# A change to a kernel

A Trainium2 kernel in raw Bass. Each change is traced through the code before it is run; then its result is given, and at the end why.

## The inputs

From the reference program:

~~~python
D_MODEL = 1024
BATCH = 1
SEQ = 512
DEPTH = 1
CHUNK = 64
N_PREV_CHUNKS = 8
BAND_CHUNKS = N_PREV_CHUNKS + 1
N_HEADS = 16
HEAD_DIM = 64
D_ATTN = N_HEADS * HEAD_DIM
D_CONV = D_MODEL
CONV_WIDTH = 3
MAX_REL = 256
D_FF = 4 * D_MODEL
N_BRANCHES = 2
EPS = 1e-6
NEG_INF = -1e30
DEPTH_2 = 2
F32 = jnp.float32
N_MIXERS = 4
GRID_W = 64
MEM_LEN = 256
NORM_EPS = 1e-6
ATT_HEADS = 16
ATT_KV_HEADS = 4
ATT_HEAD_DIM = D_MODEL // ATT_HEADS
ATT_Q_W = ATT_HEADS * ATT_HEAD_DIM
ATT_KV_W = ATT_KV_HEADS * ATT_HEAD_DIM
ROPE_THETA = 10000.0
WINDOW = 128
ATT_BLOCK = 128
NA_ROWS_MAX = 8
NA_COLS = 16
NA_QCOLS = 16
NA_KCOLS = NA_QCOLS + NA_COLS
X_HEADS = 4
X_HEAD_DIM = 128
X_W = X_HEADS * X_HEAD_DIM
HG_KEY_DIM = 128
HG_HEADS = D_MODEL // HG_KEY_DIM
HG_VAL_DIM = D_MODEL // HG_HEADS
HG_W = HG_HEADS * HG_KEY_DIM
HG_CHUNK = 16
SSM_INNER = 2 * D_MODEL
SSM_HEAD_DIM = 64
SSM_HEADS = SSM_INNER // SSM_HEAD_DIM
SSM_GROUPS = 8
SSM_HEADS_PER_GROUP = SSM_HEADS // SSM_GROUPS
def setup_inputs(seed=0):
    out = dict(first_inputs(seed))
    for name, value in second_inputs(seed + 1).items():
        if name != "x":
            out[name + "_2"] = value
    return out
def setup_inputs(seed=0):
    import zlib
    import numpy as np
    out = dict(_drawn_inputs(seed))
    spreads = {}
    factors = {'q_norm_g': 8.0,
     'k_norm_g': 8.0,
     'conv_b': 4.901,
     'b_gate': 8.0,
     'mem_norm_g_2': 4.602,
     'a_sink_2': 8.0,
     'b_lb_logits_2': 60.632,
     'ffn_conv_b_2': 4.283,
     'b_norm_g_2': 8.0}
    for name, (base, spread) in spreads.items():
        noise = np.random.default_rng([zlib.crc32(name.encode()), seed]).standard_normal(out[name].shape)
        drawn = base * np.exp(spread * noise) if base else spread * noise
        out[name] = jnp.asarray(drawn.astype(out[name].dtype))
    for name, factor in factors.items():
        out[name] = (out[name] * factor).astype(out[name].dtype)
    return out
~~~

## The kernel

This version passes the check below. Parts that the changes do not touch are left out, as marked.

~~~python
import itertools
from contextlib import ExitStack
import numpy as np
import concourse.bass as bass
from concourse import mybir
F32 = mybir.dt.float32
F32R = mybir.dt.float32r
ALU = mybir.AluOpType
ACT = mybir.ActivationFunctionType
P = 128
T = 512
D = 1024
DT = D // P
BLOCKS = T // P
# ... lines 15 to 17 left out
RING = 6
SLOT_TILES = 8
BANKS = 4
# ... lines 21 to 24 left out
P_BUFS = 2 * (LOOK + 1)
# ... lines 26 to 28 left out
X_HEADS = 4
FF2 = 2816 // P
HG_HEADS, HG_CHUNK = 8, 16
CHUNKS = T // HG_CHUNK
# ... lines 33 to 69 left out
        self.name, self.cbs, self.kt = name, cbs, kt
        self.first_slot, self.first_cb, self.prev = first_slot, first_cb, prev
        self.slots = cbs * kt // SLOT_TILES
        self.lead = name in LEAD
# ... lines 74 to 80 left out
def place_accumulators(stages, names):
    last, turn = {}, 0
    for name in names:
        st = stages[name]
        st.banks, st.before = [], []
# ... lines 86 to 93 left out
class Order:
    def __init__(self, eng, own):
        self.eng, self.own, self.count, self.last = eng, own, {}, None
    def wait(self):
        if self.last is not None:
            self.eng.wait_ge(*self.last)
    def __call__(self, ins, sem=None):
        sem = self.own if sem is None else sem
        ins.then_inc(sem, 1)
        self.count[sem] = self.count.get(sem, 0) + 1
        self.last = (sem, self.count[sem])
# ... lines 105 to 109 left out
        self.first, self.tiles, self.second = first, tiles, second
    def __getitem__(self, index):
        _, k, cols = index
        return self.first[:, k, cols] if k < self.tiles else self.second[:, k - self.tiles, cols]
class Unit:
    def __init__(self, q, k, width, bias, scale, sink, v, out_part, out_cols, last, dst, heads_bias=None):
        self.q, self.k, self.width, self.bias, self.scale, self.sink = q, k, width, bias, scale, sink
        self.v, self.out_part, self.out_cols, self.last, self.dst = v, out_part, out_cols, last, dst
        self.heads_bias = heads_bias
def build(nc, stream, x_in, mem_in, consts_in, rope_in, params_in, masks_in, ext_in, out):
# ... lines 120 to 122 left out
    for name, cbs, kt in STAGES:
# ... lines 124 to 129 left out
    with ExitStack() as ctx:
        def sem(name):
            return ctx.enter_context(nc.semaphore(name))
        KB = 1024
# ... lines 134 to 136 left out
        w_raw = sb("w_raw", [RING, D], 0)
        w_lo = sb("w_lo", [RING, SLOT_TILES, P], 0, F32R)
        w_hi = sb("w_hi", [RING, SLOT_TILES, P], 24 * KB, F32R)
        x_res = sb("x_res", [DT, T], 48 * KB)
        h_hi = sb("h_hi", [DT, T], 64 * KB, F32R)
        h_lo = sb("h_lo", [DT, T], 80 * KB, F32R)
# ... lines 143 to 148 left out
        small = {}
        for name, n in [("zero", 1), ("k_g8", 1), ("half_gate_b", 16), ("lower", 16), ("one_less", 16), ("less_one", 16), ("eps_d", 1), ("eps_q", 1),
# ... lines 151 to 158 left out
        rope = sb("rope", [2, T], at)
        ffn_tmp = sb("ffn_tmp", [2, T], at)
        at += 4 * KB
        rstd_in = sb("rstd_in", [T], at)
        at += 2 * KB
        arena = at
        assert base + arena + 96 * KB <= nc.sbuf_usable_end, (base + arena + 96 * KB, nc.sbuf_usable_end)
# ... lines 166 to 171 stand in the diff
        qk = ar("qk", [2 * DT, T], 0)
        v_tok1 = ar("v_tok1", [BLOCKS, D], 32)
        o_all = ar("o_all", [DT, T], 0)
        o_lo1 = ar("o_lo1", [DT, T], 0, F32R)
        o_hi1 = ar("o_hi1", [DT, T], 32, F32R)
        y_conv = ar("y_conv", [DT, T], 48)
        y_lo = ar("y_lo", [DT, T], 48, F32R)
# ... lines 179 to 189 left out
        up_hi, up_lo = Joined(x0_hi, 1, h_hi[:, 1:, :]), Joined(x0_lo, 1, h_lo[:, 1:, :])
# ... lines 191 to 194 left out
        o_lo2 = ar("o_lo2", [12, T], 0, F32R)
# ... lines 196 to 204 left out
        hid_hi = ar("hid_hi", [FF2, T], 0, F32R)
        hid_lo = ar("hid_lo", [FF2, T], 44, F32R)
# ... lines 207 to 222 left out
        def const(name, n=P):
            c = CONST_COLS[name]
            return consts[:, c:c + n]
# ... lines 226 to 228 left out
        acc = [ctx.enter_context(nc.psum_tensor(f"acc{i}", [P, T], F32)) for i in range(BANKS)]
        ps_s = [ctx.enter_context(nc.psum_tensor(f"ps_s{i}", [P, T], F32)) for i in range(2)]
        ps_t = ctx.enter_context(nc.psum_tensor("ps_t", [P, T], F32))
        ps_o = ctx.enter_context(nc.psum_tensor("ps_o", [P, T], F32))
# ... lines 233 to 238 left out
        loaded = [sem(f"loaded{i}") for i in range(RING)]
# ... lines 240 to 242 left out
        split_made = sem("split_made")
        slot_done = sem("slot_done")
# ... lines 245 to 247 left out
        banks = [*acc, *ps_s, ps_o]
# ... lines 249 to 252 left out
        h_ready = sem("h_ready")
        x_hi_made = sem("x_hi_made")
# ... lines 255 to 261 left out
        o_ready = sem("o_ready")
        y_ready = sem("y_ready")
        m_ready = sem("m_ready")
        u_ready = sem("u_ready")
        hid_ready = sem("hid_ready")
        x_ready = sem("x_ready")
        sq_ready = sem("sq_ready")
# ... lines 269 to 274 stand in the diff
        hid_made = sem("hid_made")
        hid_hi_made = sem("hid_hi_made")
# ... lines 277 to 283 stand in the diff
        vt_done = sem("vt_done")
        v_ready = sem("v_ready")
        rope_rot = sem("rope_rot")
        rope_done = sem("rope_done")
        s_ready = sem("s_ready")
        s_used = sem("s_used")
        p_ready = sem("p_ready")
# ... lines 291 to 324 left out
        for pair in range(HEADS // 2):
            for t, parity in itertools.product(range(BLOCKS), range(2)):
                h, off = 2 * pair + parity, HEAD_DIM * parity
                cols, last = slice(t * P, (t + 1) * P), parity == 1 and t == BLOCKS - 1
# ... lines 329 to 341 left out
        for layer in range(2):
            for h in range(X_HEADS):
                for t in range(BLOCKS):
                    units_x[layer].append(Unit(
# ... lines 346 to 348 left out
                        dst=o2[:, h + (0 if layer else DT), :]))
# ... lines 350 to 375 left out
        def _(sp):
            sp.dma_start(w_raw[:, 0, :], stream[0]).then_inc(loaded[0], 16)
            for i, part in enumerate(map(slice, X_CUTS[:-1], X_CUTS[1:])):
                sp.dma_start(x_res[:, part, :], x_in[:, part, :]).then_inc(x_loaded[i], 16)
# ... lines 380 to 384 left out
            with sp.Fori(1, n_slots // RING, 1) as it:
                for s in range(RING):
                    sp.wait_ge(slot_done, it * RING + (s + 1 - RING))
                    sp.dma_start(w_raw[:, s, :], stream[bass.ds(it * RING + s, 1)].rearrange("a p n -> p (a n)"))\
                        .then_inc(loaded[s], 16)
            for i in range(0, DT, 2):
                sp.wait_ge(x_ready, 3 * DT + i + 2)
                sp.dma_start(out[:, i:i + 2, :], x_res[:, i:i + 2, :]).then_inc(stored, 16)
            sp.wait_ge(stored, 16 * DT // 2)
        @block.gpsimd
        def _(pool):
            def split(slot):
                s = slot % RING
                pool.wait_ge(loaded[s], 16 * (slot // RING + 1))
# ... lines 399 to 403 left out
                nc.gpsimd.tensor_tensor(lo, raw, f32(hi), ALU.subtract).then_inc(split_made, 1)
            nc.gpsimd.memset(small["zero"][:], 0.0).then_inc(zero_made, 1)
# ... lines 406 to 416 left out
        def _(pe):
            n = {"sq": 0, "y": 0, "rms": 0, "v": 0, "unit": 0, "o": 0, "copied": 0, "h": 0, "x": 0}
            t_free = []
            def out_free():
                if n["copied"]:
                    pe.wait_ge(o_copied, n["copied"])
                if n["o"]:
                    pe.wait_ge(o_taken, n["o"])
# ... lines 425 to 428 left out
            def three_passes(st, ps, s, t, x_hi, x_lo, k, cols):
                hi, lo = w_hi[:, s, t, :], w_lo[:, s, t, :]
                nc.tensor.matmul(ps, hi, x_hi[:, k, 0:cols], start=(k == 0), stop=False)
                nc.tensor.matmul(ps, hi, x_lo[:, k, 0:cols], start=False, stop=False)
                mm = nc.tensor.matmul(ps, lo, x_hi[:, k, 0:cols], start=False, stop=(k == st.kt - 1))
                if t == SLOT_TILES - 1:
                    mm.then_inc(slot_done, 1)
            def bank_free(st, c):
                if st.before[c] is not None:
                    before, i = st.before[c]
                    pe.wait_ge(before.free, i + 1)
                elif st.name == "conv":
                    pe.wait_ge(stages["v1"].free, c + 1)
                elif c == BANKS:
                    pe.wait_ge(s_used, n["unit"])
                    out_free()
            def products(st, c, x_hi, x_lo, ready=None):
                bank_free(st, c)
                for k in range(st.kt):
                    tile = c * st.kt + k
                    if tile % SLOT_TILES == 0:
                        pe.wait_ge(split_made, st.first_slot + tile // SLOT_TILES + 1)
                    if ready is not None:
                        ready(k)
                    three_passes(st, banks[st.banks[c]][:], (st.first_slot + tile // SLOT_TILES) % RING,
                                 tile % SLOT_TILES, x_hi, x_lo, k, T)
            def lead_step(st, k, x_hi, x_lo, cols=T):
                for c in range(BANKS):
                    tile = k * BANKS + c
                    if k == 0:
                        bank_free(st, c)
                    if tile % SLOT_TILES == 0:
# ... lines 461 to 470 stand in the diff
                for tile in range(first, end):
                    c, k = divmod(tile, st.kt)
                    if k == 0:
                        bank_free(st, c)
                    if tile % SLOT_TILES == 0:
                        pe.wait_ge(split_made, st.first_slot + tile // SLOT_TILES + 1)
                    three_passes(st, banks[st.banks[c]][:, 0:cols], (st.first_slot + tile // SLOT_TILES) % RING,
                                 tile % SLOT_TILES, x_hi, x_lo, k, cols)
            def block_at(st, c, x_hi, x_lo):
                block_tiles(st, c * st.kt, (c + 1) * st.kt, x_hi, x_lo)
            def looped(st, body, x_hi, x_lo, ready=None, then=None):
                if st.lead:
                    lead(st, x_hi, x_lo, ready, then)
                else:
                    for j in range(body):
                        products(st, j, x_hi, x_lo, ready if j == 0 else None)
                for c in range(body, st.cbs):
                    block_at(st, c, x_hi, x_lo)
            def waits_for(sem_, first):
                return lambda k: pe.wait_ge(sem_, first + k + 1)
            def sum_square(i, tiles, ones, cols=T, sq=square):
                if i == 0:
                    n["rms"] += 1
                    take_t(rms_ready, n["rms"])
                pe.wait_ge(sq_ready, n["sq"] + 1)
                nc.tensor.matmul(ps_t[:, 0:cols], ones, sq[:, n["sq"] % sq.shape[1], 0:cols],
                                 start=(i == 0), stop=(i == tiles - 1)).then_inc(sq_used, 1)
                n["sq"] += 1
            def input_norm(k):
                for i in [k] if k < 5 else range(5, DT) if k == 5 else []:
                    sum_square(i, DT, const("ones"))
            def summed_norm():
# ... lines 503 to 509 stand in the diff
                    summed_norm()
            def transpose_v(st, c, src, blocks=BLOCKS):
                n["v"] += 1
                take_t(v_ready, n["v"])
                pe.wait_ge(st.free, c + 1)
                for b in range(blocks):
                    mm = nc.tensor.transpose(ps_t[:, b * P:(b + 1) * P], src[:, b * P:(b + 1) * P], const("ident"))
                mm.then_inc(vt_done, 1)
            def rotate(st, i):
                take_t(rope_done, i + 1)
                pe.wait_ge(st.free, i + 1)
                src = q_win[:, i, :] if i < DT else k_win[:, i - DT, :]
                nc.tensor.matmul(ps_t[:], const("rot"), src, start=True, stop=True).then_inc(rope_rot, 1)
            def scores(units, j):
# ... lines 524 to 529 left out
                for b in range(blocks):
                    cols = slice(b * P, (b + 1) * P)
                    for i, u in enumerate(pair):
                        mm = nc.tensor.matmul(ps_s[i][:, cols], u.q, u.k[:, cols], start=True, stop=True)
                        if b == blocks - 1:
                            mm.then_inc(s_ready, 1)
            def attention(units, p, p_t, also, begun=0):
                u0 = n["unit"]
                def turn(i):
# ... lines 539 to 541 left out
                    src = p[:, (u0 + i) % P_BUFS, :]
                    for b in range(u.width // P):
                        mm = nc.tensor.transpose(ps_t[:, b * P:(b + 1) * P], src[:, b * P:(b + 1) * P], const("ident"))
                    mm.then_inc(pt_made, 1)
                def weigh(j):
# ... lines 547 to 553 left out
                    for b, i in order if rows < P else sorted(order, key=lambda at: at[1]):
                        u = pair[i]
                        mm = nc.tensor.matmul(ps_o[u.out_part:u.out_part + rows, u.out_cols[0]:u.out_cols[1]], u.v[b],
                                              p_t[:, (u0 + 2 * j + i) % 2, b * P:(b + 1) * P],
                                              start=(b == 0), stop=(b == blocks - 1))
                        if b == blocks - 1:
                            mm.then_inc(pv_done, 1)
# ... lines 561 to 574 left out
            def tokens(g, x_hi, x_lo, ready, then):
                st = stages[TOKENS[g]]
                for s in range(st.slots):
                    slot = st.first_slot + s
                    pe.wait_ge(split_made, slot + 1)
                    for b in range(BLOCKS):
# ... lines 581 to 583 left out
                        for half in range(2):
# ... lines 585 to 592 left out
                            mm = nc.tensor.matmul(out_, x_hi[:, k, cols], lo, start=False, stop=(k == st.kt - 1))
                        if b == BLOCKS - 1:
                            mm.then_inc(slot_done, 1)
                        elif s == st.slots - 1:
                            mm.then_inc(tok_made, 1)
                        then(s * BLOCKS + b)
            def first_sums(at):
# ... lines 600 to 603 left out
                if at == 13:
                    take_t(rms_tok_made, 1)
                    pe.wait_ge(rms_ready, 1)
                    for b in range(BLOCKS):
                        mm = nc.tensor.transpose(ps_t[:, b * P:(b + 1) * P], rms[:, b * P:(b + 1) * P], const("ident"))
                    mm.then_inc(rms_turned, 1)
            def turn_tokens(g, at):
                if at in (2, 4, 6, 8):
# ... lines 612 to 615 left out
                    for c in range(BANKS):
                        cols = slice(c * P, (c + 1) * P)
                        mm = nc.tensor.transpose(ps_t[:, cols], qk_tok[:, i % 2, cols], const("ident"))
                    mm.then_inc(qk_turned, 1)
# ... lines 620 to 624 left out
            tokens(0, h_hi, h_lo, waits_for(h_ready, 0), first_sums)
            n["h"] += DT
            for g in range(1, 5):
                tokens(g, h_hi, h_lo, None, lambda at, g=g: turn_tokens(g - 1, at))
            tokens(5, h_hi, h_lo, None, first_scores)
            conv_st = stages["conv"]
            attention(units1, probs, probs_t, {
                i: [lambda i=i: block_tiles(conv_st, CONV_TILES * i, CONV_TILES * (i + 1), h_hi, h_lo)] for i in range(len(units1))}, LOOK)
            looped(stages["gate"], 4, h_hi, h_lo)
            st = stages["proj"]
            for c in range(st.cbs):
                if c % 2 == 0:
                    products(st, c, o_hi1, o_lo1, ready=waits_for(o_ready, 0) if c == 0 else None)
                else:
                    products(st, c, y_hi, y_lo, ready=waits_for(y_ready, 0) if c == 1 else None)
            looped(stages["out"], 4, h_hi, h_lo, ready=waits_for(m_ready, 0))
            for half in range(2):
# ... lines 642 to 679 stand in the diff
            plan = lagged(XQ_FIRST, BANKS, 10)
            for c in range(BANKS, XQ_FIRST):
                block_at(st, c, h_hi, h_lo)
                for i in plan[c]:
                    rotate(st, i)
                if 11 <= c <= 12:
                    transpose_v(st, c - 1, v_feat[:, (c - 1) % 2, :])
            pe.wait_ge(rope_ready, 10)
            mem_st = stages["memkv"]
            def mem_sums():
                for i in range(DT):
                    sum_square(i, DT, const("ones"), MEM, mem)
            def mem_lead(k):
                pe.wait_ge(h_ready, 3 * DT + k + 1)
                lead_step(mem_st, k, h_hi, h_lo, MEM)
            also = {i: [] for i in range(len(units_win) + len(units_x[0]))}
            first_xq, end_xq = XQ_FIRST * DT, st.cbs * DT
            for i, a in enumerate(range(first_xq, end_xq, XQ_TILES)):
                also[i].append(lambda a=a: block_tiles(st, a, min(a + XQ_TILES, end_xq), h_hi, h_lo))
# ... lines 699 to 701 left out
            for c in range(BANKS, mem_st.cbs):
                if c % 8 >= 4:
                    also[mem_turn(c) + 1].append(lambda c=c: transpose_v(mem_st, c, normed[:, c % 2, :], MEM // P))
            for i in range(MEM_UNITS):
                first, end = BANKS * DT + mem_cut[i], BANKS * DT + mem_cut[i + 1]
                also[MEM_FIRST + i].append(lambda first=first, end=end: block_tiles(mem_st, first, end, h_hi, h_lo, MEM))
            def mem_ready():
                pe.wait_ge(stages["a_in"].free, stages["a_in"].cbs)
                pe.wait_ge(mem_st.free, mem_st.cbs)
            also[X_FIRST - 2 * LOOK - 1].append(mem_ready)
            out_st = stages["a_out"]
            def out_lead(k):
                pe.wait_ge(o_ready, DT + k + 1)
                lead_step(out_st, k, o_hi2, o_lo2)
            for k, turn_ in enumerate(A_OUT_TURNS):
                also[X_FIRST + turn_].append(lambda k=k: out_lead(k))
            n["h"] += DT
            attention(units_win + units_x[0], probs2, probs2_t, also)
            st = out_st
            for k in range(len(A_OUT_TURNS), st.kt):
                out_lead(k)
# ... lines 723 to 729 stand in the diff
                    first = (X_HEADS + 5 * h) * DT
                    block_tiles(st, first + HEAD_TILES[j], first + HEAD_TILES[j + 1], h_hi, h_lo)
                else:
                    out_lead(2 * j)
                    out_lead(2 * j + 1)
            def out_lead(k):
                pe.wait_ge(o_ready, DT + 12 + k + 1)
                lead_step(stages["b_out"], k, o_hi3, o_lo2)
            first = X_HEADS * DT
            block_tiles(st, first, first + B_IN_TILES, h_hi, h_lo)
            pe.wait_ge(st.free, X_HEADS)
            attention(units_x[1], probs2, probs2_t, {
                i: [lambda a=a: block_tiles(st, first + a, first + min(a + B_IN_TILES, 5 * DT), h_hi, h_lo)]
                for i, a in enumerate(range(B_IN_TILES, 5 * DT, B_IN_TILES))})
            def head_scores(h, part):
                pe.wait_ge(hg_k[min(part, 1)], h + 1)
                qd, key, rest = (hg_qd_f, hg_qd_b), (hg_grow_f, hg_grow_b), hg_in[h % 2][:, 2:4, :]
                def own(d, bank, at):
                    for b in range(BLOCKS):
                        mm = nc.tensor.matmul(bank[:, at + b * P:at + (b + 1) * P], key[d][:, b * P:(b + 1) * P],
                                              qd[d][:, b * P:(b + 1) * P], start=True, stop=True)
                    return mm
                def level(d, i, bank, at):
                    half = HG_CHUNK << i
                    for b in range(BLOCKS):
# ... lines 755 to 760 left out
                        mm = nc.tensor.matmul(bank[:, at + b * P // 2:at + (b + 1) * P // 2], k_, q_, start=True, stop=True)
                    return mm
                if part == 0:
# ... lines 764 to 769 left out
                    mm = level(0, 1, ps_s[1], T // 2)
                else:
                    pe.wait_ge(hg_s, 3 * h + part)
                    if part == 1:
# ... lines 774 to 776 left out
                        mm = level(1, 1, ps_s[1], T // 2)
                    else:
                        mm = own(1, ps_s[0], 0)
                mm.then_inc(hg_st, 1)
            def head_keys(h, d):
                take_t(hg_ke, 2 * h + d + 1)
                for b in range(BLOCKS):
                    mm = nc.tensor.transpose(ps_t[:, b * P:(b + 1) * P], hg_block_k[d][:, b * P:(b + 1) * P], const("ident"))
                mm.then_inc(hg_ket, 1)
            def head_updates(h, d):
# ... lines 787 to 790 left out
                for b in range(BLOCKS - 1):
                    src = b + d
                    mm = nc.tensor.matmul(bank[:, b * P:(b + 1) * P], [hg_ke_f, hg_ke_b][d][:, src, :], hg_v[:, src, :],
                                          start=True, stop=True)
                mm.then_inc(hg_u, 1)
            def head_sum(h):
                take_t(hg_log, h + 1)
                pe.wait_ge(sq_ready, n["sq"] + 1)
                nc.tensor.matmul(ps_t[:], const("ones"), ffn_tmp[:, 0, :], start=True, stop=True).then_inc(sq_used, 1)
                n["sq"] += 1
            def head_out(h):
                pe.wait_ge(hg_chain, h + 1)
                out_free()
                for b in range(BLOCKS):
# ... lines 805 to 810 left out
                    for i, (left, right) in enumerate(parts):
                        mm = nc.tensor.matmul(ps_o[:, cols], left, right, start=(i == 0), stop=(i == len(parts) - 1))
                mm.then_inc(hg_o, 1)
# ... lines 814 to 847 left out
        def _(act):
            n = {"sq": 0, "y": 0, "rms": 0, "unit": 0, "rstd": 0, "x": 0, "next": 0}
            def squared(src, cols=T, sq=square):
                bufs = sq.shape[1]
                if n["sq"] >= bufs:
                    act.wait_ge(sq_used, n["sq"] - bufs + 1)
                nc.scalar.activation(sq[:, n["sq"] % bufs, 0:cols], src, ACT.Square).then_inc(sq_ready, 1)
                n["sq"] += 1
            def post_norm(st, sq=square):
                for i in range(DT):
# ... lines 858 to 864 stand in the diff
                    else:
                        act.wait_ge(slot_done, st.made(i))
                        src = banks[st.banks[i]][:]
                    nc.scalar.activation(sq[:, i % 2, :], src, ACT.Square).then_inc(y_sq, 1)
                n["y"] += 1
                root(n["y"], 1.0 / D, small["eps_d"][:], BLOCKS, summed=y_sum)
            def root(sums, scale, eps, cols=T, dst=rms, summed=sq_used):
                act.wait_ge(summed, sums)
                if n["rms"]:
                    act.wait_ge(rms_used, n["rms"])
                nc.scalar.activation(dst[:, 0:cols], ps_t[:, 0:cols], ACT.Sqrt, scale=scale, bias=eps).then_inc(rms_ready, 1)
# ... lines 876 to 885 stand in the diff
            def attention(units, p, p_t, also, between=None):
                u0 = n["unit"]
                def exps(i):
                    if i >= len(units):
                        return
                    u, b = units[i], (u0 + i) % P_BUFS
# ... lines 892 to 895 left out
                    if u.sink is not None:
                        nc.scalar.activation(small["sink_exp"][:, b:b + 1], u.sink[0], ACT.Exp,
                                             bias=small["neg_max"][:, b:b + 1]).then_inc(sink_ready, 1)
                    if u.last:
                        load_bias(i + 1)
                        load_bias(i + 2)
                def take(i):
# ... lines 903 to 906 left out
                    nc.scalar.activation(p_t[:, b, 0:u.width], ps_t[:, 0:u.width], ACT.Copy).then_inc(pt_ready, 1)
                def load_bias(i):
                    if i >= len(units) or units[i].heads_bias is None or not units[i].heads_bias[1]:
# ... lines 910 to 920 left out
                def out_of(j):
                    if units[2 * j + 1].last:
                        act.wait_ge(pv_done, u0 + 2 * j + 2)
                        nc.scalar.activation(units[2 * j + 1].dst, ps_o[:], ACT.Copy).then_inc(o_copied, 1)
# ... lines 925 to 937 left out
            for part, (first, end) in enumerate(zip(X_CUTS[:-1], X_CUTS[1:])):
# ... lines 939 to 941 left out
                for i in range(first, end):
                    nc.scalar.activation(h_hi[:, i, :], x_res[:, i, :], ACT.Copy, scale=param("norm1_g", i)).then_inc(x_hi_made, 1)
                    squared(x_res[:, i, :])
            root(DT, 1.0 / D, small["eps_d"][:])
            def tok_squares(i):
# ... lines 947 to 949 left out
                nc.scalar.activation(square[:, i % 2, :], token_bank[i][:], ACT.Square).then_inc(tok_square, 1)
# ... lines 951 to 966 left out
            for g in range(4):
                first = BLOCKS * g
# ... lines 969 to 984 left out
            for i in range(DT):
# ... lines 986 to 988 left out
                x_square(i)
# ... lines 990 to 992 left out
            for i in range(2 * HALF):
                t_ = u_tmp[:, i % 2, :]
                act.wait_ge(stages[f"up{i // HALF}"].free, i % HALF + 1)
                nc.scalar.activation(t_, t_, ACT.Square).then_inc(u_squared, 1)
# ... lines 997 to 1003 left out
            def gelus(layer):
                for i in range(FF2):
                    act.wait_ge(conv_ready, layer * FF2 + i + 1)
                    t_ = ffn_tmp[:, i % 2, :]
                    nc.scalar.activation(t_, t_, ACT.Gelu_apprx_tanh).then_inc(gelu_ready, 1)
                    act.wait_ge(hid_made, layer * FF2 + i + 1)
                    nc.scalar.activation(hid_hi[:, i, :], t_, ACT.Copy).then_inc(hid_hi_made, 1)
            def next_input(gain, summed=True):
                first = DT * n["next"]
                n["next"] += 1
                for i in range(DT):
# ... lines 1015 to 1021 stand in the diff
                    x_root()
                else:
                    root(n["sq"], 1.0 / D, small["eps_d"][:])
            for i in range(DT):
                act.wait_ge(stages["down1"].free, i + 1)
                x_half(i, lambda i: param("norm_g", i))
                x_square(i)
            x_root()
            def mem_squares(tiles):
                for i in tiles:
                    act.wait_ge(h_ready, 3 * DT + i + 1)
                    squared(mem[:, i, :], MEM, mem)
            also = {MEM_INPUT + 1 + i // 2: lambda i=i: mem_squares([i, i + 1]) for i in range(0, DT, 2)}
            also[MEM_SUMS] = lambda: root(n["sq"], 1.0 / D, small["eps_d"][:], MEM)
            attention(units_win + units_x[0], probs2, probs2_t, also)
            post_norm(stages["a_out"])
            next_input(lambda i: param("norm_g", 16 + i))
            gelus(0)
            post_norm(stages["ffn_out0"], sq=ffn_tmp)
# ... lines 1041 to 1044 left out
            def head_act(h, j, func, done):
                if 0 <= h < HG_HEADS:
                    act.wait_ge(st.free, X_HEADS + 5 * h + j + 1)
                    t_ = hg_in[h % 2][:, j, :]
                    nc.scalar.activation(t_, t_, func).then_inc(done, 1)
# ... lines 1050 to 1057 left out
            def head_root():
                act.wait_ge(sq_used, n["sq"])
                if n["rstd"]:
                    act.wait_ge(hg_normed, n["rstd"])
                nc.scalar.activation(ffn_tmp[:, 1, :], ps_t[:], ACT.Ln, scale=1.0 / P, bias=small["eps_v"][:]).then_inc(hg_log, 1)
                n["rstd"] += 1
                act.wait_ge(hg_log, n["rstd"])
                nc.scalar.activation(ffn_tmp[:, 1, :], ffn_tmp[:, 1, :], ACT.Exp, scale=-0.5).then_inc(hg_rstd, 1)
            def head_keys(h, d):
# ... lines 1067 to 1069 left out
                nc.scalar.activation([hg_ke_f, hg_ke_b][d][:].rearrange("p b n -> p (b n)"), ps_t[:], ACT.Copy).then_inc(hg_ke, 1)
# ... lines 1071 to 1080 left out
            def head_rest(h, d):
                act.wait_ge(hg_rest, 2 * h + d + 1)
                end, near, rest = (end_f, end_b)[d][:, 1:CHUNKS + 1], (near_f, near_b)[d][:], hg_in[h % 2][:, 2 + d, :]
                nc.scalar.activation(small["decay_" + "fb"[d]][:], end, ACT.Exp)
                nc.scalar.activation(near, near, ACT.Exp)
                nc.scalar.activation(rest, rest, ACT.Exp).then_inc(hg_rest_exp, 1)
# ... lines 1087 to 1089 left out
            for h in range(HG_HEADS):
                for d in range(2):
                    i = 8 * d + h
                    f_ = hg_in[h % 2][:, 2 + d, :]
                    act.wait_ge(hg_key[d], h + 1)
                    nc.scalar.activation(f_, f_, ACT.Ln, scale=small["one_less"][:, i:i + 1],
                                         bias=small["lower"][:, i:i + 1]).then_inc(hg_ln, 1)
                for d, (qd, grow) in enumerate([(hg_qd_f, hg_grow_f), (hg_qd_b, hg_grow_b)]):
                    act.wait_ge(hg_cum, 2 * h + d + 1)
                    b_ = hg_in[h % 2][:, 2 + d, :]
# ... lines 1100 to 1110 stand in the diff
                head_in(h + 1)
                head_keys(h, 1)
                head_forget(h + 1)
            head_square(HG_HEADS - 1)
            head_root()
            post_norm(stages["b_out"])
            next_input(lambda i: param("norm_g", 48 + i))
            gelus(1)
            post_norm(stages["ffn_out1"], sq=ffn_tmp)
        @block.vector
        def _(dve):
            step = Order(dve, dve_own)
            n = {"y": 0, "rms": 0, "v": 0, "unit": 0, "sink": 0, "o": 0, "x": 0, "x_hi": DT}
            def split(src, hi, lo, sem_, gain=None):
                step.wait()
                if gain is None:
                    step(nc.vector.tensor_copy(hi, src))
                    step.wait()
                    step(nc.vector.tensor_tensor(lo, src, f32(hi), ALU.subtract), sem_)
                else:
                    step(nc.vector.tensor_scalar(hi, src, gain, None, ALU.mult))
                    step.wait()
                    step(nc.vector.scalar_tensor_tensor(lo, src, gain, f32(hi), ALU.mult, ALU.subtract), sem_)
            def invert_rms(dst, src=rms, cols=T):
                n["rms"] += 1
                dve.wait_ge(rms_ready, n["rms"])
                step.wait()
                step(nc.vector.reciprocal(dst[:, 0:cols], src[:, 0:cols]), rms_used)
            def layer_input(src, gain, cols=T, tiles=range(DT)):
                for i in tiles:
                    split(src[:, i, 0:cols], h_hi[:, i, 0:cols], h_lo[:, i, 0:cols], h_ready, gain(i))
            def x_rest(i, gain, dst=None, part=None):
                n["x_hi"] += 1
                dve.wait_ge(x_hi_made, n["x_hi"])
                step.wait()
                step(nc.vector.scalar_tensor_tensor(h_lo[:, i, :] if dst is None else dst, x_res[:, i, :], gain(i),
                                                    f32(h_hi[:, i, :] if part is None else part), ALU.mult, ALU.subtract), h_ready)
            def x_sum(i):
# ... lines 1149 to 1166 stand in the diff
                    step(nc.vector.scalar_tensor_tensor(normed[:, i % 2, :], y_all[:, i, :], gain(i), ps_o[:], ALU.mult, ALU.mult),
                         o_taken if i == DT - 1 else None)
                def rest(i):
                    if next_gain is not None:
                        x_rest(i, next_gain)
                scaled_y(0)
                for i in range(DT):
                    step.wait()
                    step(nc.vector.tensor_tensor(x_res[:, i, :], x_res[:, i, :], normed[:, i % 2, :], ALU.add), x_ready)
# ... lines 1176 to 1189 stand in the diff
                        dve.wait_ge(y_sq, DT * n["y"] + i)
                        step.wait()
                        if i == 1:
                            step(nc.vector.tensor_copy(rstd_in[:], sq[:, 0, :]), y_sq_used)
                        else:
                            step(nc.vector.tensor_tensor(rstd_in[:], rstd_in[:], sq[:, (i - 1) % 2, :], ALU.add), y_sq_used)
                take(st, DT - 1, y_all[:, DT - 1, :])
            def scaled(st, c, dst, factor=None):
                cols = dst.shape[-1]
                dve.wait_ge(slot_done, st.made(c))
                step.wait()
                src, by = banks[st.banks[c]][:, 0:cols], rstd_in[:, 0:cols]
                if factor is None:
                    step(nc.vector.tensor_tensor(dst, src, by, ALU.mult), st.free)
                else:
                    step(nc.vector.scalar_tensor_tensor(dst, src, factor, by, ALU.mult, ALU.mult), st.free)
# ... lines 1206 to 1209 left out
            def tok_v(dst):
# ... lines 1211 to 1213 left out
                blocks = dst.shape[1]
                step(nc.vector.tensor_copy(dst, ps_t[:, 0:blocks * P].rearrange("p (b n) -> p b n", n=P)), v_ready)
            def attention(units, p, also):
                u0 = n["unit"]
                def top(i):
                    u, b = units[i], (u0 + i) % P_BUFS
                    dve.wait_ge(s_ready, u0 + i + 1)
                    if u.heads_bias is not None and u.heads_bias[1]:
# ... lines 1222 to 1266 left out
            for part, (first, end) in enumerate(zip(X_CUTS[:-1], X_CUTS[1:])):
                dve.wait_ge(x_loaded[part], 16)
                for i in range(first, end):
                    dve.wait_ge(x_hi_made, i + 1)
# ... lines 1271 to 1321 left out
            for g in range(4):
                first = BLOCKS * g
# ... lines 1324 to 1423 left out
            def conv_mlp(layer, next_gain, summed=True):
# ... lines 1425 to 1437 left out
                def hidden(i):
                    up, t_ = hid_tmp[:, i, :], ffn_tmp[:, i % 2, :]
                    scaled(st, 2 * i + 1, up)
                    dve.wait_ge(gelu_ready, layer * FF2 + i + 1)
                    step.wait()
                    step(nc.vector.tensor_tensor(t_, up, t_, ALU.mult), hid_made)
                def hidden_rest(i):
                    dve.wait_ge(hid_hi_made, layer * FF2 + i + 1)
# ... lines 1446 to 1465 left out
            for c in range(XQ_FIRST):
# ... lines 1467 to 1473 left out
                for i in plan.get(c, []):
                    dst = q_win[:, i, :] if i < DT else k_win[:, i - DT, :]
# ... lines 1476 to 1487 left out
            def mem_block(c):
                layer, j = divmod(c, 8)
# ... lines 1490 to 1493 left out
            def mem_tokens(c):
                layer, j = divmod(c, 8)
# ... lines 1496 to 1540 left out
            def head_states(h):
                for d, state in enumerate([hg_state_f, hg_state_b]):
# ... lines 1543 to 1545 left out
                    for i in range(BLOCKS - 1):
                        b = BLOCKS - 2 - i if d else i
                        done = hg_chain if d and i == BLOCKS - 2 else None
# ... lines 1549 to 1589 left out
            def decayed(dst, src, d, side, level, half, done=None):
                by = near_of(d, side, level)
                if half is None:
                    src, dst, by = by_chunk(src), by_chunk(dst), by.unsqueeze(2).to_broadcast([P, CHUNKS, HG_CHUNK])
                else:
                    m = 2 << level
                    pick = lambda ap: ap.rearrange("p (s x c t) -> p s x c t", x=2, c=m, t=HG_CHUNK)[:, :, half]
                    src = pick(src)
                    dst = pick(dst) if side else dst.rearrange("p (s c t) -> p s c t", c=m, t=HG_CHUNK)
# ... lines 1599 to 1620 left out
            def head_scores(h, part):
                dve.wait_ge(hg_st, 3 * h + part + 1)
                into = [hg_s_f, hg_s_b]
                def keep(d, level, bank, at, done=None):
                    m = MASK_COLS["fb"[d] + str(level)]
                    mask = masks[:, m:m + (P if level == 0 else P // 2)]
                    if level == 0:
                        dst = into[d][:]
                        dims = [P, BLOCKS, P]
                        src = bank[:, at:at + T].rearrange("p (b n) -> p b n", n=P)
                        mask = mask.unsqueeze(1).to_broadcast(dims)
                    else:
                        half = HG_CHUNK << (level - 1)
                        spans = P // half // 2
                        dst = into[d][:].rearrange("p b (s x t) -> p b s x t", x=2, t=half)[:, :, :, 1 - d, :]
                        src = bank[:, at:at + T // 2].rearrange("p (b s t) -> p b s t", b=BLOCKS, t=half)
# ... lines 1637 to 1726 left out
def layout(a):
# ... lines 1728 to 1735 left out
    cols = np.concatenate([np.arange(h * HEAD_DIM, (h + 1) * HEAD_DIM) for h in perm])
# ... lines 1737 to 1748 left out
    tiles = np.concatenate([np.asarray(o).reshape(-1, P, P) for o in order])
    at = 0
    for name, cbs, kt in STAGES:
        if name in LEAD:
            lead = tiles[at:at + BANKS * kt]
# ... lines 1754 to 1777 left out
~~~

## The check

Each version is built for the chip and then run in the instruction-level simulator with its race detector on. The run must end, and the outputs must be finite and agree with the reference within bounds. A version can fail by a data race, a semaphore race, a deadlock, NaN or inf, wrong values, a read of memory that it has not written, or a refusal by the build. The simulator fills memory that was never written with NaN and refuses most reads of bytes that still belong to an earlier tile.

## Change 1, to the kernel above

~~~diff
--- before.py
+++ after.py
@@ -166,6 +166,7 @@
         def ar(name, shape, kb, dtype=F32):
             return sb(name, shape, arena + int(kb * KB), dtype)
         square = ar("square", [2, T], 70)
+        x_squares = ar("x_squares", [DT, T], 0)
         rms = ar("rms", [T], 74)
         rstd = ar("rstd", [T], 56)
         normed = ar("normed", [2, T], 76)
@@ -269,6 +270,7 @@
         sq_used = sem("sq_used")
         x_sq = sem("x_sq")
         x_sq_used = sem("x_sq_used")
+        x_total = sem("x_total")
         x_summed = sem("x_summed")
         u_squared = sem("u_squared")
         u_hi_made = sem("u_hi_made")
@@ -277,7 +279,6 @@
         y_sq = sem("y_sq")
         y_sq_used = sem("y_sq_used")
         y_sum = sem("y_sum")
-        y_diag = sem("y_diag")
         y_rstd = sem("y_rstd")
         rms_ready = sem("rms_ready")
         rms_used = sem("rms_used")
@@ -461,10 +462,25 @@
                         pe.wait_ge(split_made, st.first_slot + tile // SLOT_TILES + 1)
                     three_passes(st, banks[st.banks[c]][:, 0:cols], (st.first_slot + tile // SLOT_TILES) % RING,
                                  tile % SLOT_TILES, x_hi, x_lo, k, cols)
-            def lead(st, x_hi, x_lo, ready, then=None):
+            def lead_first(st, x_hi, x_lo, halves, ready):
+                pe.wait_ge(split_made, st.first_slot + 1)
+                pe.wait_ge(x_hi_made, DT * halves + 1)
+                s = st.first_slot % RING
+                for c in range(BANKS):
+                    bank_free(st, c)
+                    ps = banks[st.banks[c]][:]
+                    nc.tensor.matmul(ps, w_hi[:, s, c, :], x_hi[:, 0, :], start=True, stop=False)
+                    nc.tensor.matmul(ps, w_lo[:, s, c, :], x_hi[:, 0, :], start=False, stop=False)
+                ready(0)
+                for c in range(BANKS):
+                    nc.tensor.matmul(banks[st.banks[c]][:], w_hi[:, s, c, :], x_lo[:, 0, :], start=False, stop=False)
+            def lead(st, x_hi, x_lo, ready, then=None, halves=None):
                 for k in range(st.kt):
-                    ready(k)
-                    lead_step(st, k, x_hi, x_lo)
+                    if k == 0 and halves is not None:
+                        lead_first(st, x_hi, x_lo, halves, ready)
+                    else:
+                        ready(k)
+                        lead_step(st, k, x_hi, x_lo)
                     if then is not None:
                         then(k)
             def block_tiles(st, first, end, x_hi, x_lo, cols=T):
@@ -503,7 +519,7 @@
                 n["rms"] += 1
                 n["x"] += 1
                 take_t(rms_ready, n["rms"])
-                pe.wait_ge(x_sq_used, DT * n["x"])
+                pe.wait_ge(x_total, n["x"])
                 nc.tensor.matmul(ps_t[:], const("ones"), rstd_in[:], start=True, stop=True).then_inc(x_summed, 1)
             def early_norm(k):
                 if k == 3:
@@ -642,38 +658,50 @@
                 looped(stages[f"up{half}"], 4, up_hi, up_lo, ready=waits_for(h_ready, n["h"]), then=early_norm)
                 looped(stages[f"down{half}"], 4, u_hi, u_lo, ready=waits_for(u_ready, half * HALF))
             n["h"] += DT
-            def post_norm():
+            def square_sums(src, first):
+                for b in range(BLOCKS):
+                    mm = nc.tensor.matmul(ps_t[:, b:b + 1], src[:, b * P:(b + 1) * P], const("ones")[:, 0:1],
+                                          start=first and b == 0, stop=not first)
+                return mm
+            def last_block(st, x_hi, x_lo, sq):
+                tiles = st.cbs * st.kt
+                block_tiles(st, tiles - st.kt, tiles - 3, x_hi, x_lo)
                 n["rms"] += 1
                 n["y"] += 1
                 take_t(rms_ready, n["rms"])
-                pe.wait_ge(y_sq_used, DT * n["y"])
+                pe.wait_ge(y_sq_used, (DT - 1) * n["y"])
+                square_sums(rstd_in, True)
+                block_tiles(st, tiles - 3, tiles, x_hi, x_lo)
+                pe.wait_ge(y_sq, DT * n["y"])
+                square_sums(sq[:, (DT - 1) % 2, :], False).then_inc(y_sum, 1)
+                out_free()
+                pe.wait_ge(rms_used, n["rms"])
                 for b in range(BLOCKS):
-                    mm = nc.tensor.matmul(ps_t[:, b:b + 1], rstd_in[:, b * P:(b + 1) * P], const("ones")[:, 0:1],
+                    mm = nc.tensor.matmul(ps_o[:, b * P:(b + 1) * P], rstd[:, b:b + 1].to_broadcast([P, P]), const("ident"),
                                           start=True, stop=True)
-                mm.then_inc(y_sum, 1)
-                out_free()
-                pe.wait_ge(y_diag, n["y"])
-                nc.tensor.matmul(ps_o[:], const("ones"), normed[:, 1, :], start=True, stop=True).then_inc(y_rstd, 1)
+                mm.then_inc(y_rstd, 1)
                 n["o"] += 1
             def conv_mlp(layer):
                 st = stages[f"ffn_in{layer}"]
-                lead(st, h_hi, h_lo, waits_for(h_ready, n["h"]))
-                for c in range(BANKS, st.cbs):
+                lead(st, h_hi, h_lo, waits_for(h_ready, n["h"]), halves=2 + 2 * layer)
+                block_at(st, BANKS, h_hi, h_lo)
+                block_tiles(st, (BANKS + 1) * DT, (BANKS + 1) * DT + DT // 2, h_hi, h_lo)
+                summed_norm()
+                block_tiles(st, (BANKS + 1) * DT + DT // 2, (BANKS + 2) * DT, h_hi, h_lo)
+                for c in range(BANKS + 2, st.cbs):
                     block_at(st, c, h_hi, h_lo)
-                    if c == BANKS:
-                        summed_norm()
                 n["h"] += DT
                 st = stages[f"ffn_out{layer}"]
-                for c in range(st.cbs):
+                for c in range(st.cbs - 1):
                     if c == 0:
                         products(st, 0, hid_hi, hid_lo, ready=waits_for(hid_ready, layer * FF2))
                     else:
                         block_at(st, c, hid_hi, hid_lo)
-                post_norm()
+                last_block(st, hid_hi, hid_lo, ffn_tmp)
             def mixer_out(st, x_hi):
-                for c in range(BANKS, st.cbs):
+                for c in range(BANKS, st.cbs - 1):
                     block_at(st, c, x_hi, o_lo2)
-                post_norm()
+                last_block(st, x_hi, o_lo2, square)
             st = stages["a_in"]
             lead(st, h_hi, h_lo, waits_for(h_ready, n["h"]), early_norm)
             n["h"] += DT
@@ -723,7 +751,7 @@
             mixer_out(st, o_hi2)
             conv_mlp(0)
             st = stages["b_in"]
-            lead(st, h_hi, h_lo, waits_for(h_ready, n["h"]), input_norm)
+            lead(st, h_hi, h_lo, waits_for(h_ready, n["h"]), input_norm, halves=3)
             n["h"] += DT
             def head_in(h, j):
                 if h < HG_HEADS:
@@ -858,7 +886,7 @@
                     if i < 2:
                         act.wait_ge(sq_used, n["sq"])
                     else:
-                        act.wait_ge(y_sq_used, DT * n["y"] + i - 1)
+                        act.wait_ge(y_sq_used, (DT - 1) * n["y"] + i - 1)
                     if i < DT - 1:
                         act.wait_ge(st.free, i + 1)
                         src = y_all[:, i, :]
@@ -876,10 +904,12 @@
                 n["rms"] += 1
             def x_half(i, gain, dst=None):
                 nc.scalar.activation(h_hi[:, i, :] if dst is None else dst, x_res[:, i, :], ACT.Copy, scale=gain(i)).then_inc(x_hi_made, 1)
-            def x_square(i):
-                if n["x"] >= 2:
-                    act.wait_ge(x_sq_used, n["x"] - 1)
-                nc.scalar.activation(square[:, n["x"] % 2, :], x_res[:, i, :], ACT.Square).then_inc(x_sq, 1)
+            def x_square(i, dst=None):
+                if dst is None:
+                    if i >= 2:
+                        act.wait_ge(x_sq_used, (DT - 1) * (n["x"] // DT) + i - 1)
+                    dst = square[:, i % 2, :]
+                nc.scalar.activation(dst, x_res[:, i, :], ACT.Square).then_inc(x_sq, 1)
                 n["x"] += 1
             def x_root():
                 root(n["x"] // DT, 1.0 / D, small["eps_d"][:], summed=x_summed)
@@ -1015,7 +1045,7 @@
                     act.wait_ge(x_ready, first + i + 1)
                     x_half(i, gain)
                     if summed:
-                        x_square(i)
+                        x_square(i, x_squares[:, i, :])
                     else:
                         squared(x_res[:, i, :])
                 if summed:
@@ -1100,11 +1130,11 @@
                     nc.scalar.activation(qd[:], b_, ACT.Exp).then_inc(hg_exp, 1)
                     nc.scalar.activation(grow[:], b_, ACT.Exp, scale=-1.0).then_inc(hg_exp, 1)
                 head_rest(h, 0)
+                head_rest(h, 1)
                 if h:
                     head_square(h - 1)
                 act.wait_ge(vt_done, v0 + h + 1)
                 nc.scalar.activation(hg_v[:].rearrange("p b n -> p (b n)"), ps_t[:], ACT.Copy).then_inc(v_ready, 1)
-                head_rest(h, 1)
                 if h:
                     head_root()
                 head_keys(h, 0)
@@ -1149,18 +1179,24 @@
                 n["x"] += 1
                 dve.wait_ge(x_sq, n["x"])
                 step.wait()
+                done = x_sq_used if i < DT - 1 else x_total
                 if i == 0:
-                    step(nc.vector.tensor_copy(rstd_in[:], square[:, 0, :]), x_sq_used)
+                    step(nc.vector.tensor_copy(rstd_in[:], square[:, 0, :]), done)
                 else:
-                    step(nc.vector.tensor_tensor(rstd_in[:], rstd_in[:], square[:, i % 2, :], ALU.add), x_sq_used)
+                    step(nc.vector.tensor_tensor(rstd_in[:], rstd_in[:], square[:, i % 2, :], ALU.add), done)
+            def x_sums():
+                for i in range(1, DT):
+                    dve.wait_ge(x_sq, n["x"] + i + 1)
+                    step.wait()
+                    first = x_squares[:, 0, :] if i == 1 else rstd_in[:]
+                    step(nc.vector.tensor_tensor(rstd_in[:], first, x_squares[:, i, :], ALU.add), x_total if i == DT - 1 else None)
+                n["x"] += DT
             def add_norm(gain, next_gain=None, summed=True):
                 n["y"] += 1
-                invert_rms(rstd, cols=BLOCKS)
-                step.wait()
-                dims = [P, BLOCKS, P]
-                step(nc.vector.tensor_tensor(normed[:, 1, :].rearrange("p (b n) -> p b n", n=P),
-                                             const("ident").unsqueeze(1).to_broadcast(dims),
-                                             rstd[:, 0:BLOCKS].unsqueeze(2).to_broadcast(dims), ALU.mult), y_diag)
+                n["rms"] += 1
+                dve.wait_ge(rms_ready, n["rms"])
+                step.wait()
+                step(nc.vector.reciprocal(rstd[:, 0:BLOCKS], rms[:, 0:BLOCKS]), rms_used)
                 dve.wait_ge(y_rstd, n["y"])
                 def scaled_y(i):
                     step.wait()
@@ -1176,14 +1212,14 @@
                     if i < DT - 1:
                         scaled_y(i + 1)
                     rest(i)
-                    if next_gain is not None and summed:
-                        x_sum(i)
+                if next_gain is not None and summed:
+                    x_sums()
             def take(st, c, dst):
                 dve.wait_ge(slot_done, st.made(c))
                 step.wait()
                 step(nc.vector.tensor_copy(dst, banks[st.banks[c]][:]), st.free)
             def take_y(st, sq):
-                for i in range(DT + 1):
+                for i in range(DT):
                     if i < DT - 1:
                         take(st, i, y_all[:, i, :])
                     if i:
~~~

### Trace

1. Hunks in order.
 - `x_squares`: [8, 512] F32, 16 KiB at arena 0. New semaphore `x_total`; `y_diag` removed.
 - PE `lead_first` and `lead(..., halves=)`: the first K tile starts on `x_hi_made`, with `x_lo` deferred to `ready(0)`.
 - `summed_norm` waits on `x_total`.
 - PE `square_sums` and `last_block` replace `post_norm`: column sums in `ps_t`, row scale broadcast into `ps_o`.
 - `conv_mlp` passes `halves=2 + 2 * layer`, and `summed_norm` moves into block 5; `mixer_out` ends with `last_block`; `b_in` passes `halves=3`.
 - ACT `post_norm` waits on `(DT - 1) * n["y"] + i - 1`; `x_square` takes a `dst`; `next_input` uses `x_squares`.
 - ACT `head_rest(h, 1)` moves up.
 - DVE: `x_sum` splits its signal, `x_sums` is new, `add_norm` drops the diagonal, and `take_y` runs DT trips.

2. Space and aliasing of `x_squares`. It lies at 0 to 16 KiB, over `o_lo2` (0 to 24) and `hid_hi` (0 to 44). The ACT write follows `x_ready`, which DVE raises after `y_rstd`, which PE raises after all matmuls of `a_out` or `b_out`; so reads of `o_lo2` are over. The next writer of `hid_hi` waits on `hid_made`, which DVE raises after `x_sums` in its own stream. Could `y_all` sit there? Its line is left out, but it is filled while PE reads `hid_hi` in `ffn_out`, so it cannot share those bytes in a passing kernel. Closed.

3. `y_sq_used` counts. `take_y` runs i = 0..7 and signals for i = 1..7, 7 per norm. ACT at i = 2 waits for 7y+1 (square 0 consumed), at i = 7 for 7y+6 (square 5 consumed). PE waits for `(DT - 1) * n["y"]` with y already raised: 7, 14, 21, 28. Square 7 is in `sq[:, 1]`, and PE waits for `y_sq` at 8y. The counts match.

4. `square_sums` in PSUM. In the first call b = 0 starts and clears the bank's bits; b = 1..3 find clear bits and overwrite their columns. The Trainium skill's PSUM page states this: a matmul without the flag overwrites where the bit is clear and adds where it is set. The second call has no start, and by that page's rule it adds to all four columns. `block_tiles` between the calls writes `banks`, which excludes `ps_t`. By that page's rule the sums are right.

5. The broadcast. The stationary operand is `rstd[:, b:b + 1].to_broadcast([P, P])`, the moving one is the identity, so out[m, n] = rstd[n]. PE waits on `rms_used` at `n["rms"]`, raised by the DVE reciprocal, so `rstd` is written first. That DVE instruction also follows the last `take`, and `y_sq` at 8y covers the ACT read of the last bank. `ps_o` is safe to overwrite.

6. `x_sq_used` and `x_total`. `x_sum` serves the `up` and `a_in` inputs, with 7 increments each. ACT at group 0, i = 2 waits for 1; group 1, i = 2 waits for 8; group 1, i = 7 waits for 13. These match. `x_total` is raised once per group by `x_sum` or `x_sums`. At i = 1 `x_sums` waits for `x_sq` n+2, which covers squares 0 and 1 because one strict FIFO engine raises them. Good.

7. `lead_first` on weights. It uses tiles 0 to 3 of a slot; the slot's tile 7 falls in k = 1, where `three_passes` raises `slot_done`. Nothing is lost. The three products are hi·hi, lo·hi, hi·lo, as before.

8. `lead_first` on the activations: `pe.wait_ge(x_hi_made, DT * halves + 1)`, then reads of `x_hi[:, 0, :]`, that is `h_hi[:, 0, :]`. Does the value point at the right group? Increments of `x_hi_made`:
 - The initial norm loop: 8, total 8.
 - The input of `up`: its lines in the ACT loop just before `x_square(i)` are left out. `x_half` has a `dst` parameter, and neither printed later call passes it; `up_hi` is `Joined(x0_hi, 1, h_hi[:, 1:, :])`, the one input that needs another destination. `x_rest` likewise has `dst` and `part`, unused in `add_norm`, and itself waits on `x_hi_made`. So this group counts 8, total 16.
 - After `down1`, the printed loop calls `x_half`: total 24.
 - `next_input` after `a_out`, feeding `ffn_in0`: 25 to 32.
 - `next_input` after `ffn_out0`, feeding `b_in`: 33 to 40.
 - `next_input` after `b_out`, feeding `ffn_in1`: 41 to 48.
 The waits are 17 for `ffn_in0`, 25 for `b_in`, 33 for `ffn_in1`. Each is a full group short. At `ffn_in0` value 24 was reached before `a_in` finished, so 17 passes at once.

9. Could another wait order PE behind the ACT write? `split_made` concerns weights only. `bank_free` waits for the `free` of a preceding stage; for `a_out` those are raised by `take` in `take_y`, before `add_norm`. The preceding `rms_used` and `y_sq` waits also come before `add_norm` updates `x_res`. ACT writes `h_hi[:, 0, :]` only after `x_ready`, which DVE raises after `y_rstd`, PE's last signal before `lead_first`. `ready(0)`, the correct `h_ready` wait, stands after the eight matmuls that read `x_hi`. So the PE reads and the ACT write have no order. PE can start right after `y_rstd`, while DVE still has `scaled_y(0)` and an add ahead of the ACT write.

10. Would h_ready numbering contradict this? `n["h"]` is 8 for `up`, 16 for `a_in`, 24 for memory (`3 * DT`), 32 for `ffn_in0`. Memory goes through the DVE split, without `x_hi_made`, so removing it gives group index 3 for `ffn_in0`, against the 2 in the code. The count agrees with step 8.

11. `head_rest(h, 1)` moved before `head_square` and the `hg_v` copy. It waits on `hg_rest` at 2h+2. Whether DVE raises that without first needing the `v_ready` of that head rests on left-out lines; no verdict is drawn from it.

12. Forecast. The norm arithmetic, new counts and aliasing close. The deciding access is the read of `h_hi[:, 0, :]` in `lead_first`, first met at `ffn_in0`, where the wait for 17 is already satisfied while the tile is made at 25. That read is unordered with the ACT write, which the race detector should report before stale values reach the outputs. The remaining doubt is the unseen loop for the `up` input.

Verdict before the run: it fails with a data race (chance of passing: 22 in 100).

### Result

The version failed with a data race.

~~~text
PsumBankConflict: PSUM bank conflict (core 0): DVE READ(acc3) and the earlier Activation READ(acc3) both use PSUM bank 3, partitions 0-31, and nothing orders them: the earlier instruction is Activation instruction #597 and engine DVE is only synchronized with Activation instructions through #596.
Prior Instruction I-15939 : ACT Activation wait:S[slot_done]>=196 out=[dt.float32@square_86_set+512:[[1024, 128], [1, 512]]] in=[dt.float32@acc3_set:[[512, 128], [1, 512]], 0, 1, 0] func=ActivationFunctionType.Square  update:S[y_sq]++1
Current Instruction I-19009 : DVE TensorCopy wait:S[y_sq_used]>=7 out=[dt.float32@y_all_126_set+3584:[[4096, 128], [1, 512]]] in=[dt.float32@acc3_set:[[512, 128], [1, 512]]]  update:S[free_a_out]++1
~~~

## Why change 1 failed

Another version passed the same check. Against the failing version:

~~~diff
--- before.py
+++ after.py
@@ -658,10 +658,10 @@
                 looped(stages[f"up{half}"], 4, up_hi, up_lo, ready=waits_for(h_ready, n["h"]), then=early_norm)
                 looped(stages[f"down{half}"], 4, u_hi, u_lo, ready=waits_for(u_ready, half * HALF))
             n["h"] += DT
-            def square_sums(src, first):
+            def square_sums(src, last):
                 for b in range(BLOCKS):
                     mm = nc.tensor.matmul(ps_t[:, b:b + 1], src[:, b * P:(b + 1) * P], const("ones")[:, 0:1],
-                                          start=first and b == 0, stop=not first)
+                                          start=False, stop=last and b == BLOCKS - 1)
                 return mm
             def last_block(st, x_hi, x_lo, sq):
                 tiles = st.cbs * st.kt
@@ -670,10 +670,11 @@
                 n["y"] += 1
                 take_t(rms_ready, n["rms"])
                 pe.wait_ge(y_sq_used, (DT - 1) * n["y"])
-                square_sums(rstd_in, True)
+                nc.tensor.matmul(ps_t[:, 0:BLOCKS], const("ones"), small["zero"][:].to_broadcast([P, BLOCKS]), start=True, stop=False)
+                square_sums(rstd_in, False)
                 block_tiles(st, tiles - 3, tiles, x_hi, x_lo)
                 pe.wait_ge(y_sq, DT * n["y"])
-                square_sums(sq[:, (DT - 1) % 2, :], False).then_inc(y_sum, 1)
+                square_sums(sq[:, (DT - 1) % 2, :], True).then_inc(y_sum, 1)
                 out_free()
                 pe.wait_ge(rms_used, n["rms"])
                 for b in range(BLOCKS):
@@ -683,7 +684,7 @@
                 n["o"] += 1
             def conv_mlp(layer):
                 st = stages[f"ffn_in{layer}"]
-                lead(st, h_hi, h_lo, waits_for(h_ready, n["h"]), halves=2 + 2 * layer)
+                lead(st, h_hi, h_lo, waits_for(h_ready, n["h"]), halves=3 + 2 * layer)
                 block_at(st, BANKS, h_hi, h_lo)
                 block_tiles(st, (BANKS + 1) * DT, (BANKS + 1) * DT + DT // 2, h_hi, h_lo)
                 summed_norm()
@@ -751,7 +752,7 @@
             mixer_out(st, o_hi2)
             conv_mlp(0)
             st = stages["b_in"]
-            lead(st, h_hi, h_lo, waits_for(h_ready, n["h"]), input_norm, halves=3)
+            lead(st, h_hi, h_lo, waits_for(h_ready, n["h"]), input_norm, halves=4)
             n["h"] += DT
             def head_in(h, j):
                 if h < HG_HEADS:
@@ -1229,6 +1230,7 @@
                             step(nc.vector.tensor_copy(rstd_in[:], sq[:, 0, :]), y_sq_used)
                         else:
                             step(nc.vector.tensor_tensor(rstd_in[:], rstd_in[:], sq[:, (i - 1) % 2, :], ALU.add), y_sq_used)
+                dve.wait_ge(y_sq, DT * (n["y"] + 1))
                 take(st, DT - 1, y_all[:, DT - 1, :])
             def scaled(st, c, dst, factor=None):
                 cols = dst.shape[-1]
~~~

`take_y` shrinks from `range(DT + 1)` to `range(DT)`. Its body waits `dve.wait_ge(y_sq, DT * n["y"] + i)`, so the old trip i = 8 waited for the eighth square before `take(st, DT - 1, y_all[:, DT - 1, :])`. Now the highest wait is i = 7.

For `a_out`, `n["y"]` is 0 in `take_y`. DVE is thus ordered behind seven squares, through Activation #596. The eighth square, #597, reads the bank itself (`src = banks[st.banks[i]][:]`, here acc3), and ACT waits there only for `y_sq_used` at 6 and for `act.wait_ge(slot_done, st.made(i))`. The final `take` waits for the same product. Both engines may read acc3 at once, which is the pair in the message.

The repair's `dve.wait_ge(y_sq, DT * (n["y"] + 1))` before the `take` restores the lost order and cures it. The deciding rule is in the message and in the Trainium skill's PSUM page: two engines on one bank and quadrant collide, reads against reads included. A chip would be harmed too: when the reads overlap, it raises `PSUM_COLLISION` and readers mostly get wrong data.

The trace in hindsight. It reached the outcome by a wrong cause. Steps 8 and 9 decided it, on the early `x_hi_made` wait in `lead_first`. That is likely a real second race: the passing version waits for 25, 33 and 41, the counts step 8 derived, so it lacks this fault. Step 8 rested partly on the left-out loop for the `up` input; the repaired values support its count, though no message shows that race.

Step 12 is false: "The norm arithmetic, new counts and aliasing close" overlooks DVE's wait, 7 where 8 is needed, and the deciding access was not the read of `h_hi` at `ffn_in0` but the reads of acc3 at `a_out`. Step 1 listed the shorter loop, but step 3 checked only `y_sq_used` and PE's `y_sq` wait.

Step 11 stayed open on left-out lines; the pass raises no objection.

To carry over. When a loop loses its last trip, list the waits that trip made and check each access after the loop against them, including two engines that only read one PSUM bank.
